# A change to a kernel

A Trainium2 kernel in raw Bass. Each change is traced through the code before it is run; then its result is given, and at the end why.

## The inputs

From the reference program:

~~~python
D_MODEL = 1024
BATCH = 1
SEQ = 512
DEPTH = 1
SB_HEADS = 16
SB_HEAD_DIM = 64
SB_WIDTH = SB_HEADS * SB_HEAD_DIM
RET_HEADS = 4
RET_QK_DIM = 256
RET_V_DIM = 2 * RET_QK_DIM
RET_QK_WIDTH = RET_HEADS * RET_QK_DIM
RET_V_WIDTH = RET_HEADS * RET_V_DIM
N_BRANCH = 2
BLOCK = 128
D_FF = -(-8 * D_MODEL // (3 * 256)) * 256
ROPE_BASE = 10000.0
EPS = 1e-6
N_MOD = 6
IN_SPLITS = (SB_WIDTH, 2 * SB_WIDTH, 3 * SB_WIDTH,
             3 * SB_WIDTH + RET_QK_WIDTH,
             3 * SB_WIDTH + 2 * RET_QK_WIDTH,
             3 * SB_WIDTH + 2 * RET_QK_WIDTH + RET_V_WIDTH,
             3 * SB_WIDTH + 2 * RET_QK_WIDTH + 2 * RET_V_WIDTH)
IN_WIDTH = 3 * SB_WIDTH + 2 * RET_QK_WIDTH + 2 * RET_V_WIDTH + N_BRANCH * D_MODEL
MEM_LEN = 256
MIX_WIDTH = D_MODEL
GDN_HEADS = 4
GDN_HEAD_DIM = 128
GDN_WIDTH = GDN_HEADS * GDN_HEAD_DIM
CFM_WIDTH = MIX_WIDTH - GDN_WIDTH
GDN_SHORT_CONV = 4
CHUNK = 64
CFM_KERNEL = 31
XATTN_HEADS = 4
D_FF_2 = 2816
FFN_CONV = 3
def setup_inputs(seed=0):
    out = dict(first_inputs(seed))
    for name, value in second_inputs(seed + 1).items():
        if name != "x":
            out[name + "_2"] = value
    return out
def setup_inputs(seed=0):
    import zlib
    import numpy as np
    out = dict(_drawn_inputs(seed))
    spreads = {}
    factors = {'g_norm1': 3.233,
     'b_branch': 8.0,
     'g_norm2': 3.221,
     'cfm_ln_b_2': 4.643,
     'ffn_conv_b_2': 3.966,
     'cfm_dw_b_2': 2.728}
    for name, (base, spread) in spreads.items():
        noise = np.random.default_rng([zlib.crc32(name.encode()), seed]).standard_normal(out[name].shape)
        drawn = base * np.exp(spread * noise) if base else spread * noise
        out[name] = jnp.asarray(drawn.astype(out[name].dtype))
    for name, factor in factors.items():
        out[name] = (out[name] * factor).astype(out[name].dtype)
    return out
~~~

## The kernel

This version passes the check below. Parts that the changes do not touch are left out, as marked.

~~~python
from contextlib import ExitStack, contextmanager
import numpy as np
import concourse.bass as bass
from concourse import mybir
F32 = mybir.dt.float32
F32R = mybir.dt.float32r
BF16 = mybir.dt.bfloat16
ALU = mybir.AluOpType
ACT = mybir.ActivationFunctionType
AX = mybir.AxisListType
P = 128
D = 1024
KT = D // P
T = 512
NB = T // P
# ... lines 16 to 44 left out
class At:
    def __init__(self, c, i=None, m=0):
        self.c, self.i, self.m = c, i, m
    def __add__(self, k):
        return At(self.c + k, self.i, self.m)
    def val(self):
        return self.c if self.i is None else self.i * self.m + self.c
    def slot(self, n):
        assert self.m % n == 0
        return self.c % n
    def div(self, n):
        assert self.m % n == 0
        return At(self.c // n, self.i, self.m // n)
class Count:
    def __init__(self, eng, sem):
        self.eng, self.sem, self.at = eng, sem, At(0)
    def own(self, ins):
        ins.then_inc(self.sem, 1)
        self.at = self.at + 1
        self.eng.wait_ge(self.sem, self.at.val())
    def next(self, n=1):
        self.at = self.at + n
        self.eng.wait_ge(self.sem, self.at.val())
    def skip(self, n=1):
        self.at = self.at + n
@contextmanager
def loop(eng, n, counts):
    start = [c.at.c for c, _ in counts]
    with eng.Fori(0, n) as i:
        for (c, per), s in zip(counts, start):
            c.at = At(s, i, per)
        yield i
        for (c, per), s in zip(counts, start):
            assert c.at.c == s + per, (str(c.sem), c.at.c - s, per)
    for (c, per), s in zip(counts, start):
        c.at = At(s + n * per)
# ... lines 81 to 85 left out
TILES = [
# ... lines 87 to 104 left out
U0, N_UNITS = starts(PHASES)
T0, _ = starts(TILES)
# ... lines 107 to 129 left out
def build_program(nc, dram):
    ctx = ExitStack()
    with ctx:
# ... lines 133 to 157 left out
        two_sums = fixed("two_sums", (P, KT + 1))
# ... lines 159 to 166 left out
        spare = fixed("spare", (P, T))
        rs_sb = spare[:]
        norm_at = at[0]
        sqacc = fixed("sqacc", (P, T))
        sqt = fixed("sqt", (P, T))
# ... lines 172 to 216 left out
        xt = [sqacc[:], sqt[:], gb[:], xt3[:]]
# ... lines 218 to 223 left out
        def product(m):
            return [sqacc[:], sqt[:], tn[:, 0, :], tn[:, 1, :], late[:, 0, :], late[:, 1, :], late[:, 2, :],
# ... lines 226 to 229 left out
        state = [spare[:], sqacc[:]]
        (memf, mem_hi, mem_lo, yv, kmt, vm, qx, px, pxt, xcols), _ = overlay(
            over, ("memf", (P, KT, MEM), F32), ("mem_hi", (P, KT, MEM), F32R), ("mem_lo", (P, KT, MEM), F32R),
            ("yv", (P, KT, T), F32), ("kmt", (P, KT, MEM), F32), ("vm", (P, 2, D), F32), ("qx", (P, KT, T), F32),
            ("px", (P, 2, NB, MEM), F32), ("pxt", (P, 2, 2 * T), F32), ("xcols", (P, 2, 3, NB), F32))
        (xo_hi, xo_lo, yv_o), _ = overlay(over, ("xo_hi", (P, KT, T), F32R), ("xo_lo", (P, KT, T), F32R),
                                          ("yv_o", (P, KT, T), F32))
        msq = bt[:, :, :].rearrange("p c n -> p (c n)")
        ht2 = sqt
        (g_hi, g_lo), _ = overlay(over, ("g_hi", (P, FT, T), F32R), ("g_lo", (P, FT, T), F32R))
        (yv2,), _ = overlay(x_at, ("yv2", (P, KT, T), F32))
        acc = ctx.enter_context(nc.psum_tensor("acc", [P, 2 * T], F32))
        aux = ctx.enter_context(nc.psum_tensor("aux", [P, 6 * T], F32))
        rs = aux[:, 5 * T:6 * T]
        def bank(t):
            b = t.slot(2)
            return acc[:, b * T:(b + 1) * T]
# ... lines 247 to 252 left out
        hi_ready, lo_ready, unit_used = sem("hi_ready"), sem("lo_ready"), sem("unit_used")
        acc_free = [sem("acc_free0"), sem("acc_free1")]
        S = {n: sem(n) for n in (
            "dve_step", "act_step", "pool_step",
            "decay_free", "decay_loaded", "consts_loaded", "x_loaded", "tables_loaded", "consts_ready", "stored",
            "ada0_loaded0", "ada0_loaded1", "ada0_loaded2", "ada0_loaded3", "ada1_loaded", "ada_used",
            "ada_ready", "c_ready_act",
            "sq_ready", "stat_ready", "root_ready", "recip_ready", "rs_ready", "res_ready", "rsq_ready", "rsq_used",
            "hs_ready", "hrecip_ready", "tap_ready", "tap_used", "normed", "norm_hi", "x_ready",
            "v_ready", "z_ready", "log_ready", "sp_ready", "sp_hi_ready", "sp_split",
            "log_a_ready", "prob_ready", "qk_hi_ready", "qk_ready", "vp_ready", "tile_done", "osb_hi_ready", "osb_ready",
            "gate_ready", "msb_ready", "qk_rot", "rv_ready", "rsc_done", "rsc_ready", "oraw_ready",
            "oprod_ready", "orh_ready", "or_ready", "merged_f", "merged_hi", "merged",
            "resid_ready", "hidden_f", "hidden_hi", "hidden",
# ... lines 267 to 281 left out
        def _(sp_):
            def load(u):
                s = u.slot(RING)
                if u.i is not None or u.c >= RING:
                    sp_.wait_ge(lo_ready, (u + (1 - RING)).val())
                if u.i is None:
                    src = dram["weights"][u.c]
                else:
                    src = dram["weights"][bass.ds(u.val(), 1), :, :].rearrange("a p n -> (a p) n")
                sp_.dma_start(raw[s][:], src).then_inc(raw_loaded[s], 16)
# ... lines 292 to 310 left out
            with sp_.Fori(0, RET_H) as i:
                for j in range(16):
                    if 6 <= j < 14:
                        n = At(2 * KT + j - 6, i, 8)
                        sp_.wait_ge(S["ada_used"], n.val())
# ... lines 316 to 332 left out
        def _(pool):
            step = Count(pool, S["pool_step"])
            rsq, used = Count(pool, S["rsq_ready"]), Count(pool, S["rsq_used"])
            def add_square(k):
# ... lines 337 to 339 left out
                if k == KT - 1:
                    pool.sem_inc(S["sq_ready"], 1)
# ... lines 342 to 345 left out
            def split_lo(u):
                s = u.slot(RING)
                pool.wait_ge(hi_ready, (u + 1).val())
# ... lines 349 to 373 left out
            pool.sem_inc(S["cf_pool"], 1)
            for j in range(RING):
                split_lo(At(U0["mix_out"] + j))
            split_units(U0["mix_out"] + RING, U0["kv"])
            for j in range(AHEAD):
                split_lo(At(U0["kv"] + j))
            rsq.skip(KT)
            used.skip(KT - 1)
# ... lines 382 to 385 left out
        def _(act):
            step = Count(act, S["act_step"])
            own = {n: Count(act, S[n]) for n in S}
            def f(out, in_, func=ACT.Copy, **kw):
                return nc.scalar.activation(out, in_, func, **kw)
            def split_hi(u):
                if u.i is None and u.c >= NU:
                    return
                s = u.slot(RING)
                act.wait_ge(raw_loaded[s], (u.div(RING).val() + 1) * 16)
                if u.i is not None or u.c >= RING:
                    act.wait_ge(unit_used, (u + (1 - RING)).val())
                f(w_hi[s][:], raw[s][:]).then_inc(hi_ready, 1)
            def root(scale):
                own["stat_ready"].next()
                own["root_ready"].own(f(rcol[:, 0:NB], rs[:, 0:NB], ACT.Sqrt, scale=scale, bias=eps[:, 0:1]))
            def roots(sums, scale, dst, done, small=0):
                step.own(f(sums, sums, ACT.Ln, scale=scale, bias=eps[:, small:small + 1]))
                done.own(f(dst, sums, ACT.Exp, scale=-0.5))
# ... lines 405 to 408 left out
                                         bias=mod[:, shift * KT + k:shift * KT + k + 1]))
            def square_tile(k):
# ... lines 411 to 416 stand in the diff
                if k >= 3:
                    own["rsq_used"].next()
                own["rsq_ready"].own(f(aux[:, (2 + k % 2) * T:(3 + k % 2) * T] if k else sqacc[:], resid[:, k, :], ACT.Square))
                if k == KT - 1:
                    own["rsq_used"].next(2)
# ... lines 422 to 426 left out
            own["rsq_used"].next(2)
# ... lines 428 to 441 left out
            def qk_tile(u, t, dst, scale):
                split_hi(u + AHEAD)
                act.wait_ge(unit_used, (u + 1).val())
                own["qk_hi_ready"].own(f(dst[:], bank(t), scale=scale))
            qk_tile(u, At(0), qt_hi, SC)
            qk_tile(u + 1, At(1), kt_hi, 1.0)
            def pair(p):
# ... lines 449 to 465 left out
                    own["tile_done"].next()
# ... lines 467 to 479 left out
                act.wait_ge(unit_used, (u + 1).val())
                step.own(f(gates[:, p, :], bank(t), ACT.Identity, bias=cols[:, C0["b_branch"] + p:C0["b_branch"] + p + 1]))
                nc.scalar.sem_inc(acc_free[t.slot(2)], 1)
# ... lines 483 to 487 left out
                    own["tile_done"].next()
                    own["osb_hi_ready"].own(f(osb_hi[:, PAIRS - 1, :], bank(At(31))))
                split_hi(At(U0["sb_out"] + n + AHEAD))
            with loop(act, RET_H, [(own["rv_ready"], 4), (own["tile_done"], 8), (own["oraw_ready"], 4),
# ... lines 492 to 496 left out
                act.wait_ge(unit_used, (u0 + 8).val())
                for b in range(NB):
                    own["rv_ready"].own(f(rv[:, b, :], aux[:, (2 + b) * T:(3 + b) * T]))
                def gate(e):
                    split_hi(u0 + 8 + e + AHEAD)
                    act.wait_ge(unit_used, (u0 + 8 + e + 1).val())
                    own["gate_ready"].own(f(gate_t[:, e % 2, :], bank(At(e)), ACT.Silu))
                    nc.scalar.sem_inc(acc_free[e % 2], 1)
# ... lines 505 to 509 left out
                for e in range(RET_VT):
                    own["tile_done"].next()
                    own["oraw_ready"].own(f(oraw[:, e, :], bank(At(e))))
                    nc.scalar.sem_inc(acc_free[e % 2], 1)
# ... lines 514 to 520 left out
                own["tile_done"].skip(4)
                for j in range(4):
                    split_hi(u0 + 12 + j + AHEAD)
            with loop(act, 2, [(own["gate_ready"], 4), (own["merged_f"], 4), (own["merged_hi"], 4)]) as i:
                for n in range(4):
                    u = At(U0["merge"] + n, i, 4)
                    split_hi(u + AHEAD)
                    act.wait_ge(unit_used, (u + 1).val())
                    own["gate_ready"].own(f(gate_t[:, n % 2, :], bank(At(n)), ACT.Sigmoid,
                                            bias=cols[:, bass.ds(i * 4 + (C0["b_branch"] + KT + n), 1)]))
                    nc.scalar.sem_inc(acc_free[n % 2], 1)
# ... lines 532 to 539 left out
            with loop(act, FT // 2, [(own["gate_ready"], 2), (own["hidden_f"], 2), (own["hidden_hi"], 2)]) as i:
                for n in range(2):
                    u, t = At(U0["ff_in"] + 2 * n, i, 4), At(2 * n)
                    split_hi(u + AHEAD)
                    act.wait_ge(unit_used, (u + 1).val())
                    own["gate_ready"].own(f(gate_t[:, n, :], bank(t), ACT.Silu))
                    nc.scalar.sem_inc(acc_free[t.slot(2)], 1)
# ... lines 547 to 560 left out
            f(sqt[:], resid[:, KT - 1, :], ACT.Square).then_inc(S["sq_ready"], 1)
# ... lines 562 to 567 left out
            def free(t):
                nc.scalar.sem_inc(acc_free[t.slot(2)], 1)
# ... lines 570 to 693 left out
            for k in range(CFM_T):
                own["cfc_ready"].next()
                own["cfsq_ready"].own(f(cfin[:, k, 0:T], cfy[:, k, :], ACT.Square))
# ... lines 697 to 699 left out
            own["stat_ready"].next()
            roots(bank(At(T0["mix_out"] + 1)), 1.0 / (CFM_T * P), bank(At(T0["mix_out"] + 1)), own["rs_ready"])
# ... lines 702 to 714 left out
            own["memsq_ready"].own(f(msq, flat(memf[:, :, :]), ACT.Square))
            own["memstat_done"].next()
            roots(aux[:, 4 * T:4 * T + MEM], 1.0 / D, aux[:, 4 * T:4 * T + MEM], own["memroot_ready"])
            for n in range(1, 5):
                split_hi(At(U0["mix_out"] + n + AHEAD))
            own["memn_ready"].next()
# ... lines 721 to 726 stand in the diff
                split_hi(u + AHEAD)
                act.wait_ge(unit_used, (u + 1).val())
                own["km_ready"].own(f(kmt[:, n, :], bank(t)[:, 0:MEM]))
                free(t)
# ... lines 731 to 753 left out
            def values_hi(h):
                for d in range(2):
                    own["tile_done"].next()
                    own["xo_hi_ready"].own(f(xo_hi[:, 2 * h + d, :], bank(At(T0["xq"] + V_AT[2 * h + d]))))
            own["tile_done"].skip(6)
# ... lines 759 to 770 left out
            split_hi(At(U0["xo"] + AHEAD))
            values_hi(1)
            turned(2)
            exps(3)
            values_hi(2)
            turned(3)
# ... lines 777 to 782 stand in the diff
                own["res_ready"].next()
                own["norm_hi"].own(f(x_hi[:, k, :], resid[:, k, :], scale=norm_g[4][:, k:k + 1]))
                own["rsq_ready"].own(f(yv_o[:, k, :], resid[:, k, :], ACT.Square))
# ... lines 786 to 790 left out
            def first_tap(m, src, n):
# ... lines 792 to 794 left out
                own["conv0_ready"].own(f(tn[:, m, :], src, ACT.Identity, scale=w, bias=b))
# ... lines 796 to 798 left out
            def hidden_half(n):
                own["conv2_ready"].next()
                own["hidden_f"].next()
                own["hidden_hi"].own(f(at_tile(g_hi, n), ht2[:]))
            def at_tile(buf, k):
                return buf[:, bass.ds(k, 1), :].rearrange("p a n -> p (a n)")
# ... lines 805 to 815 left out
            with loop(act, FT // 2 - 2, [(own["scaled"], 4), (own["conv0_ready"], 4), (own["conv2_ready"], 4),
                                         (own["silu2_ready"], 2), (own["hidden_f"], 2), (own["hidden_hi"], 2)]) as i:
                for n in range(2):
                    for m in range(2):
                        split_hi(At(U0["up"] + 12 + 2 * n + m, i, 4))
                        first_tap(m, up_bank(8 + 2 * n + m), i * 4 + (8 + 2 * n + m))
                    gate_half()
# ... lines 823 to 828 stand in the diff
            own = {n: Count(dve, S[n]) for n in S}
            step = own["dve_step"]
            V = nc.vector
            def col(name, k):
                return cols[:, bass.ds(k + C0[name], 1)]
            def free(t):
                V.sem_inc(acc_free[t.slot(2)], 1)
            def at_tile(buf, k):
                return buf[:, bass.ds(k, 1), :].rearrange("p a n -> p (a n)")
            def take_rs():
                own["rs_ready"].next()
                step.own(V.tensor_copy(rs_sb, rs))
            def evict(dst, t, end=None):
                (end or step).own(V.tensor_tensor(dst, bank(t), rs_sb, ALU.mult))
                free(t)
            dve.wait_ge(S["consts_loaded"], 48)
            sm = {n: small[:, SM0[n]:SM0[n] + P] for n, _ in SMALL}
            ready = own["consts_ready"]
            step.own(V.memset(eps[:, 0:1], EPS))
            ready.own(V.memset(eps[:, 1:2], EPS * EPS))
            ready.own(V.tensor_copy(negtri_r[:], sm["neg_tri"]))
            ready.own(V.tensor_scalar(negone_r[:], sm["ones"], -1.0, None, ALU.mult))
            ready.own(V.tensor_copy(ident_b[:], sm["ident"]))
            ready.own(V.tensor_scalar(mask_b[:], sm["keep"], -NEG, NEG, ALU.mult, ALU.add))
            ready.own(V.tensor_scalar(causal_b[:], sm["tri"], -NEG, NEG, ALU.mult, ALU.add))
            def ada(w, dst, k):
                c = c_act[:, k:k + 1]
                if k == 0:
                    return V.tensor_scalar(dst[:], w, c, None, ALU.mult)
                return V.scalar_tensor_tensor(dst[:], w, c, dst[:], ALU.mult, ALU.add)
            def invert():
                own["root_ready"].next()
                own["recip_ready"].own(V.reciprocal(rcol[:, 0:NB], rcol[:, 0:NB]))
# ... lines 862 to 944 left out
            def rotate(u, dst):
                a, b = bank(At(0)), bank(At(1))
                dve.wait_ge(unit_used, (u + 1).val())
# ... lines 948 to 950 left out
                dve.wait_ge(unit_used, (u + 2).val())
# ... lines 952 to 964 left out
            own["tile_done"].skip(PAIRS)
            own["sq_ready"].skip(1)
            with loop(dve, RET_H, [(own["recip_ready"], 1), (own["rs_ready"], 1), (step, 10 + 3 + 6 + 1 + 1 + 16), (own["qk_rot"], 2), (own["ada_used"], 8), (own["ada1_loaded"], 16 * KT),
# ... lines 968 to 982 left out
                V.sem_inc(S["decay_free"], 1)
                own["decay_free"].skip()
# ... lines 985 to 996 left out
                step.own(V.tensor_tensor(mod[:, bass.ds(i * KT + 2 * KT, KT)], aux[:, 4 * T:4 * T + KT],
                                         cols[:, bass.ds(i * KT + (C0["b_ada"] + 2 * KT), KT)], ALU.add))
                own["tile_done"].skip(RET_VT)
                take_rs()
                for n in range(KT):
                    if n % 2 == 0:
                        own["tile_done"].next()
                    else:
                        dve.wait_ge(unit_used, (u0 + 12 + n // 2 + 1).val())
                    evict(sqt[:], At(n))
                    step.own(V.tensor_tensor(pret[:, n, :], pret[:, n, :], sqt[:], ALU.add))
            step.own(V.scalar_tensor_tensor(gain2[:], mod[:, 4 * KT:5 * KT], 1.0,
                                            cols[:, C0["g_norm2"]:C0["g_norm2"] + KT], ALU.add, ALU.mult))
            with loop(dve, 2, [(step, 4), (own["gate_ready"], 4), (own["merged_f"], 4), (own["merged_hi"], 4),
                               (own["merged"], 4)]) as i:
                for n in range(4):
                    own["gate_ready"].next()
                    m = mt[:, n % 2, :]
                    step.own(V.tensor_tensor(m, gate_t[:, n % 2, :], at_tile(pret, i * 4 + n), ALU.mult))
                    own["merged_f"].own(V.tensor_tensor(m, m, at_tile(msb, i * 4 + n), ALU.add))
# ... lines 1017 to 1028 stand in the diff
                    dve.wait_ge(unit_used, At(U0["out"] + n + 1, i, 4).val())
                    residual(At(n), i * 4 + n, 2)
            V.sem_inc(S["sq_ready"], 1)
            own["sq_ready"].skip()
            invert()
            norm(gain2, mod[:, 3 * KT:4 * KT])
            with loop(dve, FT // 2, [(own["gate_ready"], 2), (own["hidden_f"], 2), (own["hidden_hi"], 2),
                                     (own["hidden"], 2)]) as i:
                for n in range(2):
                    u, t = At(U0["ff_in"] + 2 * n + 1, i, 4), At(2 * n + 1)
                    own["gate_ready"].next()
                    dve.wait_ge(unit_used, (u + 1).val())
                    own["hidden_f"].own(V.tensor_tensor(ht[:, n, :], bank(t), gate_t[:, n, :], ALU.mult))
                    free(t)
                    own["hidden_hi"].next()
                    own["hidden"].own(V.tensor_tensor(at_tile(h_lo, i * 2 + n), ht[:, n, :],
                                                      at_tile(h_hi, i * 2 + n).bitcast(F32), ALU.subtract))
            g_f = cols[:, C0["g_final"]:C0["g_final"] + KT]
            step.own(V.tensor_tensor(two_sums[:, 0:KT], g_f, g_f, ALU.mult))
            step.own(V.tensor_scalar(two_sums[:, 0:KT], two_sums[:, 0:KT], EPS, None, ALU.add))
            step.own(V.memset(two_sums[:, KT:KT + 1], 1.0))
            step.own(V.tensor_tensor(gain1[:], g_f, cols[:, C0["norm_g"]:C0["norm_g"] + KT], ALU.mult))
            for n in range(KT):
                r = resid[:, n, :]
                if n % 4 < 3:
                    own["tile_done"].next()
# ... lines 1055 to 1057 left out
                own["res_ready"].own(V.scalar_tensor_tensor(r, bank(At(n)), mod[:, 5 * KT + n:5 * KT + n + 1], r,
                                                            ALU.mult, ALU.add))
                free(At(n))
                if n == 0:
# ... lines 1062 to 1073 stand in the diff
                                                          ALU.mult, ALU.subtract))
            def param(name, k=0, n=1):
                return cols[:, C0[name] + k:C0[name] + k + n]
# ... lines 1077 to 1085 left out
            def next_residual(y, gain, x_gain):
                own["rs_ready"].next()
                own["rsq_ready"].skip(KT)
                own["rsq_used"].skip(KT - 1)
                added = aux[:, 4 * T:5 * T]
                def low(k):
# ... lines 1092 to 1094 left out
                    own["rsq_ready"].next()
                    if k:
                        own["rsq_used"].own(V.tensor_tensor(sqacc[:], sqacc[:], aux[:, (2 + k % 2) * T:(3 + k % 2) * T], ALU.add))
                for k in range(KT):
                    if y is None:
                        own["res_ready"].own(V.scalar_tensor_tensor(resid[:, k, :], resid[:, k, :], gain[:, k:k + 1], rs,
                                                                    ALU.mult, ALU.mult))
                    else:
                        step.own(V.scalar_tensor_tensor(added, y[:, k, :], gain[:, k:k + 1], rs, ALU.mult, ALU.mult))
                        own["res_ready"].own(V.tensor_tensor(resid[:, k, :], resid[:, k, :], added, ALU.add))
# ... lines 1105 to 1107 left out
                V.sem_inc(S["sq_ready"], 1)
                own["sq_ready"].skip()
                invert()
                take_rs()
            def up_residual():
                own["rs_ready"].next()
# ... lines 1114 to 1123 left out
                    own["res_ready"].own(V.tensor_tensor(resid[:, k, :], resid[:, k, :], added, ALU.add))
# ... lines 1125 to 1131 left out
                V.sem_inc(S["sq_ready"], 1)
# ... lines 1133 to 1303 left out
            def next_state(c):
                after, add = state[c % 2], aux[:, 4 * T:5 * T]
# ... lines 1306 to 1313 left out
                own["s_ready"].own(V.tensor_tensor(after, after, add, ALU.add))
# ... lines 1315 to 1332 left out
            for k in range(CFM_T):
                own["cfc_ready"].own(V.scalar_tensor_tensor(cfy[:, k, :], bank(At(T0["mix_out"])), -1.0 / (CFM_T * P),
                                                            cfy[:, k, :], ALU.mult, ALU.add))
# ... lines 1336 to 1340 left out
            own["rs_ready"].next()
            for k in range(CFM_T):
                own["cfn_ready"].own(V.scalar_tensor_tensor(cfy[:, k, :], cfy[:, k, :], param("ln_g", k),
                                                            bank(At(T0["mix_out"] + 1)), ALU.mult, ALU.mult))
                if k == 0:
                    gated_output(2)
            for k in range(CFM_T):
                own["norm_hi"].next()
                own["xc_ready"].own(V.tensor_tensor(x_lo[:, GDN_H + k, :], cfy[:, k, :], x_hi[:, GDN_H + k, :].bitcast(F32),
                                                    ALU.subtract))
                if k == 1:
# ... lines 1352 to 1377 stand in the diff
                        ins = V.scalar_tensor_tensor(memf[:, k, :], memf[:, k, :], param("mem_g", k),
                                                     aux[:, 4 * T:4 * T + MEM], ALU.mult, ALU.mult)
                        (step if k < KT - 1 else own["memn_ready"]).own(ins)
# ... lines 1381 to 1387 stand in the diff
                dve.wait_ge(unit_used, U0["xq"] + n + 1)
                evict(qx[:, n, :], At(T0["xq"] + Q_AT[n]), own["qx_ready"])
# ... lines 1390 to 1402 left out
            def out_low(h):
                for d in range(2):
                    t, k = At(T0["xq"] + V_AT[2 * h + d]), 2 * h + d
                    own["xo_hi_ready"].next()
                    own["xo_ready"].own(V.tensor_tensor(xo_lo[:, k, :], bank(t), xo_hi[:, k, :].bitcast(F32), ALU.subtract))
                    free(t)
            own["tile_done"].skip(KT)
# ... lines 1410 to 1423 left out
            out_low(1)
            row_max(3)
# ... lines 1426 to 1440 stand in the diff
                dve.wait_ge(unit_used, (u + 1).val())
                src = up_bank(n)
                own["scaled"].own(V.tensor_tensor(src, src, rs_sb, ALU.mult))
            def up_taps(n, c):
                m, src = n % 2, up_bank(n)
                own["conv0_ready"].next()
                for d in range(1, CONV_F):
                    w, y = cols[:, bass.ds(c * CONV_F + (C0["ff_conv"] + CONV_F - 1 - d), 1)], tn[:, m, d:]
                    ins = V.scalar_tensor_tensor(y, src[:, 0:T - d], w, y, ALU.mult, ALU.add)
                    (step if d < CONV_F - 1 else own["conv2_ready"]).own(ins)
                j = n if n < 6 else (n - 6) % 4
                if j < 2:
                    V.sem_inc(acc_free[j], 1)
                elif j < 4:
                    V.sem_inc(S["up_free"], 1)
# ... lines 1456 to 1463 left out
            def up_low(k):
                own["hidden_hi"].next()
                own["hidden"].own(V.tensor_tensor(at_tile(g_lo, k), ht2[:], at_tile(g_hi, k).bitcast(F32), ALU.subtract))
# ... lines 1467 to 1470 left out
            with loop(dve, FT // 2 - 3, [(step, 4), (own["scaled"], 4), (own["conv0_ready"], 4), (own["conv2_ready"], 4),
# ... lines 1472 to 1474 left out
                    up_block(4 + n, At(U0["up"] + 8 + 2 * n, i, 4), i * 4 + (8 + 2 * n))
                    up_low(i * 2 + (4 + n))
# ... lines 1477 to 1491 stand in the diff
                step.own(V.scalar_tensor_tensor(yv2[:, k, :], yv2[:, k, :], norm_g[5][:, k:k + 1], rs, ALU.mult, ALU.mult))
                own["resid_ready"].own(V.tensor_tensor(resid[:, k, :], resid[:, k, :], yv2[:, k, :], ALU.add))
        @block.tensor
        def _(pe):
            own = {n: Count(pe, S[n]) for n in S}
            M = nc.tensor.matmul
            ones = small[:, SM0["ones"]:SM0["ones"] + P]
            ident = small[:, SM0["ident"]:SM0["ident"] + P]
            def wait_bank(t):
                if t.i is not None or t.c >= 2:
                    pe.wait_ge(acc_free[t.slot(2)], t.div(2).val())
            def weights(u):
                pe.wait_ge(lo_ready, (u + 1).val())
# ... lines 1505 to 1511 left out
            def pair_tiles(u, t, hi, lo, ready):
# ... lines 1513 to 1515 left out
                for k in range(KT):
                    ready.next()
                    for j, (wh, wl) in enumerate(w):
# ... lines 1519 to 1521 left out
            def lead(phase, t0, hi, lo, ready, between=None):
                u, t = At(U0[phase]), At(t0)
                pair_tiles(u, t, hi, lo, ready)
# ... lines 1525 to 1536 left out
            def token_tiles(u, banks, hi=x_hi, lo=x_lo, ready=None):
                for j in range(4):
                    wh, wl = weights(u + j)
                    for kk in range(2):
                        k = 2 * j + kk
                        if ready:
                            ready.next()
                        for b, bk in enumerate(banks):
# ... lines 1545 to 1548 left out
            def column_sums(at_, sources, blocks=NB):
                for k, src in enumerate(sources):
                    for b in range(blocks):
                        m = M(aux[:, at_ + b:at_ + b + 1], src[:, b * P:(b + 1) * P], ones[:, 0:1],
                              start=k == 0 and b == 0, stop=k == len(sources) - 1, skip_group_check=True)
# ... lines 1554 to 1559 left out
            def stat(sources=None):
                if sources is None:
                    own["sq_ready"].next()
                column_sums(5 * T, sources or [sqacc]).then_inc(S["stat_ready"], 1)
# ... lines 1564 to 1569 stand in the diff
            def modulation(src, m=0):
                for n in range(KT):
                    at_ = 4 * T + m * KT + n
                    ins = M(aux[:, at_:at_ + 1], src[:, n * P:(n + 1) * P], ones[:, 0:1], start=True, stop=True)
# ... lines 1574 to 1577 left out
            stat()
            spread_rs()
            own["ada_used"].next(KT)
            modulation(adac0[:, 1, :], 1)
            token_tiles(At(0), (0, 1, 2, 3), ready=own["x_ready"])
# ... lines 1583 to 1589 left out
            def values(t):
# ... lines 1591 to 1597 left out
                m.then_inc(S["tile_done"], 1)
            def log_a(h):
                own["sp_split"].next()
                for j in TRI_ORDER:
                    a, w = TRI_AT[j], TRI_W[j]
                    for part in (sp_hi[h], sp_lo[h]):
                        M(zp[h][:, a:a + w], negtri_r[:], part[:, a:a + w], start=False, stop=False, skip_group_check=True)
                        for l in range(j + 1, NB):
                            b, v = TRI_AT[l], TRI_W[l]
                            M(zp[h][:, a + w - v:a + w], negone_r[:], part[:, b:b + v],
                              start=False, stop=False, skip_group_check=True)
                    m = M(zp[h][:, a:a + P], ident_b[:], mask_b[:], start=False, stop=True, skip_group_check=True)
# ... lines 1610 to 1657 left out
            with loop(pe, RET_H, [(own["qk_rot"], 2), (own["rv_ready"], 4), (own["rsc_ready"], 1), (own["sq_ready"], 1), (own["recip_ready"], 1),
# ... lines 1659 to 1674 left out
                for e in range(RET_VT):
# ... lines 1676 to 1681 left out
                    m.then_inc(S["tile_done"], 1)
# ... lines 1683 to 1688 left out
                def project(n, e):
# ... lines 1690 to 1692 left out
                    if e == RET_VT - 1:
                        m.then_inc(unit_used if n % 2 else S["tile_done"], 1)
# ... lines 1695 to 1714 left out
            def down(phase, t0, hi, lo):
# ... lines 1716 to 1718 left out
                with pe.Fori(0, 2) as i:
                    for n in range(4):
                        t = At(t0 + n, i, 4)
                        wait_bank(t)
                        for k in range(FT):
                            if n == 0 and k >= FT - 2:
                                pe.wait_ge(S["hidden"], (done + (k + 3 - FT)).val())
# ... lines 1726 to 1736 left out
                            elif k == FT - 1:
                                m.then_inc(S["tile_done"], 1)
# ... lines 1739 to 1741 left out
            def two_stats():
# ... lines 1743 to 1745 left out
                M(rs, last, sqt[:], start=False, stop=True).then_inc(S["stat_ready"], 1)
                M(aux[:, 4 * T:5 * T], one, sqacc[:], start=True, stop=False)
                M(aux[:, 4 * T:5 * T], one, sqt[:], start=False, stop=True).then_inc(S["stat_ready"], 1)
# ... lines 1749 to 1771 left out
            def mask_row(c):
                own["egr_ready"].next()
                for h in range(GDN_H):
                    m = M(aux[:, c * T + h * P:c * T + (h + 1) * P], ident_b[:], causal_b[:], start=False, stop=True,
                          skip_group_check=True)
# ... lines 1777 to 1916 left out
            def output_sums(c):
# ... lines 1918 to 1920 left out
                M(rs, ones, kdec[:, c * T:(c + 1) * T], start=True, stop=True).then_inc(S["ostat_done"], 1)
# ... lines 1922 to 1929 left out
            def channel_squares():
# ... lines 1931 to 1934 left out
                m.then_inc(S["stat_ready"], 1)
            within(0)
            for c in range(NB):
# ... lines 1938 to 1942 left out
                if c:
                    own["nwt_ready"].next()
                    own["s_ready"].next()
                    for h in range(GDN_H):
                        hh = slice(h * P, (h + 1) * P)
                        m = M(aux[:, T + h * P:T + (h + 1) * P], nwt[c % 2][:, hh], before[:, hh], start=False, stop=True,
                              skip_group_check=True)
# ... lines 1950 to 1972 left out
            mix_u = At(U0["mix_out"])
            mix_banks = [bank(mix_t), bank(mix_t + 1), aux[:, 0:T], aux[:, 2 * T:3 * T]]
            mix_w = [weights(mix_u + n) for n in range(4)]
            def gated(n, first, end, last):
                out, (wh, wl) = mix_banks[n][:, first:end], mix_w[n]
                for k in range(GDN_H):
                    M(out, wt(wh, k), x_hi[:, k, first:end], start=n != 1 and first == 0 and k == 0, stop=False,
                      skip_group_check=True)
                    M(out, wt(wh, k), x_lo[:, k, first:end], start=False, stop=False, skip_group_check=True)
                    m = M(out, wt(wl, k), x_hi[:, k, first:end], start=False, stop=last and k == GDN_H - 1,
                          skip_group_check=True)
                return m
            def channels(n, k):
                out, (wh, wl) = mix_banks[n], mix_w[n]
                M(out, wt(wh, k), x_hi[:, k, :], start=n == 1 and k == GDN_H, stop=False, skip_group_check=True)
                M(out, wt(wh, k), x_lo[:, k, :], start=False, stop=False, skip_group_check=True)
                M(out, wt(wl, k), x_hi[:, k, :], start=False, stop=False, skip_group_check=True)
            def memory_sums():
                own["memsq_ready"].next()
                for k in range(KT):
                    m = M(aux[:, 4 * T:4 * T + MEM], ones, msq[:, k * MEM:(k + 1) * MEM], start=k == 0, stop=k == KT - 1)
# ... lines 1994 to 2005 left out
            for n in range(4):
                gated(n, 0 if n == 1 else half, T, True).then_inc(unit_used, 1)
                if n == 0:
# ... lines 2009 to 2015 stand in the diff
                if n == 0:
                    spread_rs()
            token_tiles(At(U0["kv"] + 8), (0, 1), mem_hi, mem_lo)
            stat()
            token_tiles(At(U0["kv"] + 12), (2, 3), mem_hi, mem_lo)
            spread_rs()
            own["x_ready"].next(KT)
            def queries(n):
                tile(At(U0["xq"] + n), At(T0["xq"] + Q_AT[n]), x_hi, x_lo)
# ... lines 2025 to 2043 left out
            def value(h):
                own["pxt_ready"].next()
                for d in range(2):
                    t, k = At(T0["xq"] + V_AT[2 * h + d]), 2 * h + d
# ... lines 2048 to 2051 left out
                    m.then_inc(S["tile_done"], 1)
            def project(n, first, end):
                wh, wl = weights(At(U0["xo"] + n))
# ... lines 2055 to 2089 left out
            project(0, 6, 8)
            project(1, 6, 8)
            project(2, 4, 8)
# ... lines 2093 to 2099 stand in the diff
                    m = three(up_bank(n), wt(wh, k), wt(wl, k), x_hi[:, k, :], x_lo[:, k, :], k == 0, k == KT - 1)
                if end == KT:
                    m.then_inc(unit_used, 1)
            wait_bank(At(T0["up"]))
            wait_bank(At(T0["up"] + 1))
# ... lines 2105 to 2108 left out
            stat()
            up_part(4, 0, KT // 2)
            spread_rs()
# ... lines 2112 to 2118 left out
            for n in (6, 7):
                wait_bank(At(T0["up"] + n - 4))
                up_tile(n, At(U0["up"] + n))
            with loop(pe, FT // 2 - 2, [(own["up_free"], 2)]) as i:
                for n in range(8, 12):
                    if n < 10:
                        own["up_free"].next()
                    else:
# ... lines 2127 to 2133 stand in the diff
def token_units(w):
    k, n = w.shape
    return w.reshape(k // (2 * P), 2, P, n // T, T).transpose(3, 0, 2, 1, 4).reshape(-1, P, UNIT)
# ... lines 2137 to 2221 left out
def kernel(**inputs):
# ... lines 2223 to 2226 left out
    dram = {n: nc.dram_tensor(f"in_{n}", a.shape, mybir.dt.from_np(a.dtype), kind="ExternalInput").ap()
            for n, a in arrays.items()}
    dram["out"] = nc.dram_tensor("out", (P, KT, T), F32, kind="ExternalOutput").ap()
# ... lines 2230 to 2233 left out
~~~

## The check

Each version is built for the chip and then run in the instruction-level simulator with its race detector on. The run must end, and the outputs must be finite and agree with the reference within bounds. A version can fail by a data race, a semaphore race, a deadlock, NaN or inf, wrong values, a read of memory that it has not written, or a refusal by the build. The simulator fills memory that was never written with NaN and refuses most reads of bytes that still belong to an earlier tile.

## Change 1, to the kernel above

~~~diff
--- before.py
+++ after.py
@@ -411,6 +411,9 @@
                 if k >= 3:
                     own["rsq_used"].next()
                 own["rsq_ready"].own(f(tn[:, k % 2, :] if k else sqacc[:], resid[:, k, :], ACT.Square))
+            def last_square(src, u):
+                act.wait_ge(unit_used, u)
+                f(sqt[:], src, ACT.Square).then_inc(S["sq_ready"], 1)
             def scaled_tile(k, gain):
                 own["res_ready"].next()
                 own["norm_hi"].own(f(x_hi[:, k, :], resid[:, k, :], scale=gain[:, k:k + 1]))
@@ -721,6 +724,7 @@
             own["mem_hi_ready"].own(f(mem_hi[:], memf[:]))
             for n in range(5, 8):
                 split_hi(At(U0["mix_out"] + n + AHEAD))
+            last_square(bank(At(T0["mix_out"] + 5)), U0["mix_out"] + 8)
             root(1.0 / D)
             for n in range(KT):
                 u, t = At(U0["kv"] + n), At(T0["kv"] + n)
@@ -777,6 +781,7 @@
             values_hi(3)
             for n in range(1, 8):
                 split_hi(At(U0["xo"] + n + AHEAD))
+            last_square(bank(At(T0["xo"] + 3)), U0["xo"] + 8)
             split_hi(At(U0["up"] + AHEAD))
             root(1.0 / D)
             for k in range(KT):
@@ -823,6 +828,7 @@
                     hidden_half(i * 2 + (4 + n))
             for u in range(U0["down"] + 1, U0["down"] + 24):
                 split_hi(At(u + AHEAD))
+            last_square(bank(At(T0["down"] + 7)), U0["down"] + 24)
             root(1.0 / D)
         @block.vector
         def _(dve):
@@ -1017,12 +1023,13 @@
                     own["merged_hi"].next()
                     own["merged"].own(V.tensor_tensor(at_tile(m_lo, i * 4 + n), m,
                                                       at_tile(m_hi, i * 4 + n).bitcast(F32), ALU.subtract))
+            squares = aux[:, 4 * T:5 * T]
             def residual(t, k, gate, last=None):
                 r = at_tile(resid, k)
                 step.own(V.scalar_tensor_tensor(r, bank(t), mod[:, bass.ds(k + gate * KT, 1)], r, ALU.mult, ALU.add))
                 free(t)
-                step.own(V.tensor_tensor(sqt[:], r, r, ALU.mult))
-                step.own(V.tensor_tensor(sqacc[:], sqacc[:], sqt[:], ALU.add))
+                step.own(V.tensor_tensor(squares, r, r, ALU.mult))
+                step.own(V.tensor_tensor(sqacc[:], sqacc[:], squares, ALU.add))
             step.own(V.memset(sqacc[:], 0.0))
             with loop(dve, 2, [(step, 12)]) as i:
                 for n in range(4):
@@ -1062,12 +1069,12 @@
                     step.own(V.tensor_tensor(sqacc[:], r, r, ALU.mult))
                     step.own(V.tensor_scalar(spare[:], sqacc[:], two_sums[:, 0:1], None, ALU.mult))
                 elif not last:
-                    step.own(V.tensor_tensor(sqt[:], r, r, ALU.mult))
-                    step.own(V.scalar_tensor_tensor(spare[:], sqt[:], two_sums[:, n:n + 1], spare[:], ALU.mult, ALU.add))
+                    step.own(V.tensor_tensor(squares, r, r, ALU.mult))
+                    step.own(V.scalar_tensor_tensor(spare[:], squares, two_sums[:, n:n + 1], spare[:], ALU.mult, ALU.add))
                     if n < KT - 2:
-                        step.own(V.tensor_tensor(sqacc[:], sqacc[:], sqt[:], ALU.add))
+                        step.own(V.tensor_tensor(sqacc[:], sqacc[:], squares, ALU.add))
                     else:
-                        V.tensor_tensor(sqacc[:], sqacc[:], sqt[:], ALU.add).then_inc(S["sq_ready"], 1)
+                        V.tensor_tensor(sqacc[:], sqacc[:], squares, ALU.add).then_inc(S["sq_ready"], 1)
                         own["sq_ready"].skip(2)
                 own["norm_hi"].next()
                 own["x_ready"].own(V.scalar_tensor_tensor(x_lo[:, n, :], r, gain1[:, n:n + 1], x_hi[:, n, :].bitcast(F32),
@@ -1352,26 +1359,30 @@
                     output_low(2)
             gated_output(3)
             output_low(3)
-            def sublayer_tile(t, dst):
-                step.own(V.tensor_copy(dst, bank(t)))
-                free(t)
-                step.own(V.tensor_tensor(sqt[:], dst, dst, ALU.mult))
-                step.own(V.tensor_tensor(sqacc[:], sqacc[:], sqt[:], ALU.add))
-            def end_squares():
-                V.sem_inc(S["sq_ready"], 1)
-                own["sq_ready"].skip()
-            step.own(V.memset(sqacc[:], 0.0))
-            def sublayer_sums(dst):
-                step.own(V.tensor_tensor(sqt[:], dst, dst, ALU.mult))
-                step.own(V.tensor_tensor(sqacc[:], sqacc[:], sqt[:], ALU.add))
+            def sublayer_tile(n, src, dst, home, t=None):
+                if n == KT - 1:
+                    own["sq_ready"].next(2)
+                    step.own(V.tensor_copy(dst, src))
+                else:
+                    step.own(V.tensor_copy(dst, src))
+                    step.own(V.tensor_tensor(home, src, dst, ALU.mult))
+                if t is not None:
+                    free(t)
+                if n == 0:
+                    step.own(V.tensor_copy(sqacc[:], home))
+                elif n < KT - 1:
+                    step.own(V.tensor_tensor(sqacc[:], sqacc[:], home, ALU.add))
+                if n == KT - 2:
+                    V.sem_inc(S["sq_ready"], 1)
             for n in range(KT):
-                dve.wait_ge(unit_used, U0["mix_out"] + n + 1)
+                if n < KT - 1:
+                    dve.wait_ge(unit_used, U0["mix_out"] + n + 1)
                 if n in (2, 3):
                     b = (0, 2)[n - 2]
-                    step.own(V.tensor_copy(yv[:, n, :], aux[:, b * T:(b + 1) * T]))
-                    sublayer_sums(yv[:, n, :])
+                    sublayer_tile(n, aux[:, b * T:(b + 1) * T], yv[:, n, :], aux[:, 3 * T:4 * T])
                 else:
-                    sublayer_tile(At(T0["mix_out"] + (n if n < 2 else n - 2)), yv[:, n, :])
+                    t = At(T0["mix_out"] + (n if n < 2 else n - 2))
+                    sublayer_tile(n, bank(t), yv[:, n, :], aux[:, 3 * T:4 * T], t)
                 if n == 0:
                     own["memroot_ready"].next()
                     for k in range(KT):
@@ -1381,7 +1392,6 @@
                 elif n == 5:
                     own["mem_hi_ready"].next()
                     own["mem_ready"].own(V.tensor_tensor(mem_lo[:], memf[:], mem_hi[:].bitcast(F32), ALU.subtract))
-            end_squares()
             invert()
             next_residual(yv, norm_g[1], norm_g[2])
             def queries(n):
@@ -1426,15 +1436,14 @@
             normalize(3)
             out_low(2)
             out_low(3)
-            step.own(V.memset(sqacc[:], 0.0))
             for n in range(KT):
-                dve.wait_ge(unit_used, U0["xo"] + n + 1)
+                if n < KT - 1:
+                    dve.wait_ge(unit_used, U0["xo"] + n + 1)
                 if n < 4:
-                    step.own(V.tensor_copy(yv_o[:, n, :], aux[:, n * T:(n + 1) * T]))
-                    sublayer_sums(yv_o[:, n, :])
+                    sublayer_tile(n, aux[:, n * T:(n + 1) * T], yv_o[:, n, :], squares)
                 else:
-                    sublayer_tile(At(T0["xo"] + n - 4), yv_o[:, n, :])
-            end_squares()
+                    t = At(T0["xo"] + n - 4)
+                    sublayer_tile(n, bank(t), yv_o[:, n, :], squares, t)
             invert()
             up_residual()
             def up_scaled(n, u):
@@ -1477,15 +1486,13 @@
             for n in range(FT - 2, FT):
                 up_block(n, At(U0["up"] + 2 * n), 2 * n, ahead=n < FT - 1)
                 up_low(n)
-            step.own(V.memset(sqacc[:], 0.0))
-            with loop(dve, 2, [(step, 12), (own["tile_done"], 3)]) as i:
-                for n in range(4):
-                    if n < 3:
-                        own["tile_done"].next()
-                    else:
-                        dve.wait_ge(unit_used, At(U0["down"] + 12, i, 12).val())
-                    sublayer_tile(At(T0["down"] + n, i, 4), at_tile(yv2, i * 4 + n))
-            end_squares()
+            for n in range(KT):
+                if n % 4 < 3:
+                    own["tile_done"].next()
+                elif n < KT - 1:
+                    dve.wait_ge(unit_used, U0["down"] + 12 * (n // 4 + 1))
+                t = At(T0["down"] + n)
+                sublayer_tile(n, bank(t), yv2[:, n, :], squares, t)
             invert()
             own["rs_ready"].next()
             for k in range(KT):
@@ -1564,6 +1571,13 @@
             def spread_rs():
                 own["recip_ready"].next()
                 spread(5 * T, 0).then_inc(S["rs_ready"], 1)
+            def two_part_stat():
+                for k, src in enumerate((sqacc, sqt)):
+                    own["sq_ready"].next()
+                    for b in range(NB):
+                        m = M(aux[:, 5 * T + b:5 * T + b + 1], src[:, b * P:(b + 1) * P], ones[:, 0:1],
+                              start=k == 0 and b == 0, stop=k == 1, skip_group_check=True)
+                m.then_inc(S["stat_ready"], 1)
             def stat_spread():
                 stat()
                 spread_rs()
@@ -2009,7 +2023,7 @@
                     memory_sums()
             for n in range(4, 8):
                 tile(mix_u + n, mix_t + (n - 2), x_hi, x_lo)
-            stat()
+            two_part_stat()
             own["mem_ready"].next()
             for n in range(KT):
                 tile(At(U0["kv"] + n), At(T0["kv"] + n), mem_hi, mem_lo, width=MEM)
@@ -2093,7 +2107,8 @@
             project(3, 4, 8)
             for n in range(4, KT):
                 tile(At(U0["xo"] + n), At(T0["xo"] + n - 4), xo_hi, xo_lo)
-            stat_spread()
+            two_part_stat()
+            spread_rs()
             def up_part(n, first, end):
                 wh, wl = weights(At(U0["up"] + n))
                 for k in range(first, end):
@@ -2127,7 +2142,8 @@
                         wait_bank(At(T0["up"] + n - 6, i, 2))
                     up_tile(n, At(U0["up"] + n, i, 4))
             down("down", T0["down"], g_hi, g_lo)
-            stat_spread()
+            two_part_stat()
+            spread_rs()
 def feature_units(w):
     k, n = w.shape
     return w.reshape(k // P, P, n // P, P).transpose(2, 1, 0, 3).reshape(n // P, P, k)
~~~

### Trace

1. Hunks in order.
- ACT gains `last_square(src, u)`: waits `unit_used`, squares a PSUM bank into `sqt`, increments `sq_ready`.
- ACT calls it after the `mix_out` splits, after the `xo` splits and after the `down` splits, each before `root`.
- DVE `residual` and the final-norm loop keep squares in `squares = aux[:, 4T:5T]` instead of `sqt`.
- DVE `sublayer_tile` is rewritten. `end_squares`, `sublayer_sums` and the memsets go. The `mix_out` loop uses `aux[:, 3T:4T]` as home.
- The `xo` loop and the unrolled `down` loop use `squares`.
- PE gains `two_part_stat`, which replaces `stat` at three places.

2. Operand legality. `V.tensor_tensor(squares, r, r)` reads SBUF twice and writes fp32 PSUM. `V.tensor_tensor(home, src, dst, ALU.mult)` has `src` in PSUM and `dst` in SBUF. `sqacc + squares` and `scalar_tensor_tensor(spare, squares, ..., spare)` each have one PSUM tensor. The Trainium skill's PSUM page allows one PSUM tensor input per VectorE instruction and 4-byte writes. All are legal. ACT reads a PSUM bank and writes `sqt` in SBUF, also legal.

3. Step counts. `residual` still makes three `step.own` calls, so 4 trips give 12, matching `loop(dve, 2, [(step, 12)])`. The old `down` loop carried 12 steps and 3 `tile_done`. The unrolled form needs no constant, and `Count` advances `tile_done` by 3 for n=0..2 and 3 for n=4..6. For n=3 the wait is `U0["down"] + 12`, equal to the old first trip. These close.

4. Bank 4 as scratch. In the final-norm loop the last DVE add carries `.then_inc(S["sq_ready"], 1)`. `two_stats` writes `aux[:, 4T:5T]` afterwards. Its opening lines, 1743 to 1745, are left out, so its exact wait is unseen. In `mix_out`, home is bank 3 and the `mix_banks` are `acc` and aux 0 and 2; `memory_sums` is in bank 4. No printed line there puts PE in bank 3. In `xo`, tiles 0 to 3 are in aux 0 to 3 and the scratch is bank 4. The `up_part(4, ...)` matmuls come only after `two_part_stat`. Nothing printed collides.

5. First write of `sqacc`. The memset is gone. For n=0, `step.own(V.tensor_copy(sqacc[:], home))` writes all of it from the product just waited for, and n=1..6 add. Seven tiles are covered, and tile 7 is ACT's. The sum is complete: PE accumulates `sqacc` with k=0 and `sqt` with k=1. `start` is set only at k=0, b=0, so the bits of columns 1 to 3 are cleared once and later columns overwrite and then add. The arithmetic closes.

6. The last tile's bank. Could ACT's read and DVE's copy meet in one bank? At n=7 DVE does `own["sq_ready"].next(2)` and only then `V.tensor_copy(dst, src)`. With s the old value, it waits for s+2, which needs both DVE's own increment at n=6 and ACT's. ACT's increment sits on the activation and fires at completion. ACT itself waited for `unit_used >= U0["mix_out"] + 8`, so tile 7 is in PSUM. The free follows the copy. No collision and no cycle: DVE issues its increment before waiting, and ACT does not depend on DVE's tile 7. This closes.

7. The PE side with real values. Let `sq_ready` be s. `two_part_stat` runs:
`for k, src in enumerate((sqacc, sqt)):` then `own["sq_ready"].next()`.
So k=0 waits for s+1 and reads `sqacc`; k=1 waits for s+2 and reads `sqt`. The increments come from DVE (`V.sem_inc(S["sq_ready"], 1)` at n=6) and from ACT (`last_square`). Is DVE's always first?

8. Test of that order at `mix_out`. ACT reaches `last_square` after `own["memn_ready"].next()`, which DVE signals inside n=0, then `mem_hi`, then `split_hi` calls. Those wait only for `raw_loaded` and `unit_used`. Then comes `unit_used >= U0 + 8`. PE's tile 7 is `tile(mix_u + 7, mix_t + 5)`. Its slot was last used by `mix_t + 3`, which is n=5. DVE frees that inside `sublayer_tile(5)`, before the n=5 `sqacc` add and before all of n=6. DVE's n=6 work (copy, multiply, add, increment) therefore has no edge to PE's tile 7 or to ACT's square. If DVE is late, ACT's increment makes `sq_ready` s+1 while the n=6 add to `sqacc` is still outstanding.

9. Consequence. PE's first wait can then be met by ACT's increment, and the matmuls read `sqacc` while DVE writes it. On usual timing the 24 or so matmuls of tile 7 outlast DVE's three operations, so the value read is likely right. Timing is not an edge, however: engines are ordered only by semaphores, and this semaphore does not say which producer arrived. PE itself has no other wait on DVE between tile 7 and these matmuls.

10. Same pattern at the other sites. At `xo`, tile 7 is `bank(At(T0["xo"] + 3))`, whose slot was freed at n=5, so n=6 is again unordered. At `down`, tile 7's slot was used by tile 5, with the same result. The earlier pair of increments from DVE and ACT feeds `two_stats`, whose wait is left out. DVE's `next(2)` is sound because it needs both.

11. Reuse of `sqt`. ACT writes it after the `unit_used` of the last tile. For `down`, `ht2` is `sqt` and its last DVE read is `up_low`, whose `hidden` increment PE waits for in `down`. PE's own earlier `sqt` read is followed by `stat_ready`, which ACT awaits in `root`. This closes for the printed users.

12. Weighing. Arithmetic, banks and counts hold. The fault met first is in `two_part_stat` at `mix_out`: the wait for s+1 can be satisfied by either of two unordered increments. The read of `sqacc` behind it is the resulting data race, but the ambiguous wait comes first. A race detector should report a semaphore race on `sq_ready`; values would probably be correct otherwise.

Verdict before the run: it fails with a semaphore race (chance of passing: 14 in 100).

### Result

The version failed with a semaphore race.

~~~text
SemaphoreRace: Activation (I-2854) increments semaphore 127:sq_ready from 9 to 10 and is not ordered after PE (I-11099)'s wait for it >= 9, which can be met by DVE (I-5419) (incremented it to 9) and also by this update: on hardware the wait may pass after either.
~~~

## Trying a fix

Steps 7 to 9 found this fault. In the message, DVE (I-5419) supplies 9, PE (I-11099) waits for 9, and Activation (I-2854) supplies 10. PE must wait once for both increments before reading `sqacc` or `sqt`; the shared helper serves all three sites.

~~~diff
--- before.py
+++ after.py
@@ -1573,6 +1573,6 @@
                 spread(5 * T, 0).then_inc(S["rs_ready"], 1)
             def two_part_stat():
+                own["sq_ready"].next(2)
                 for k, src in enumerate((sqacc, sqt)):
-                    own["sq_ready"].next()
                     for b in range(NB):
                         m = M(aux[:, 5 * T + b:5 * T + b + 1], src[:, b * P:(b + 1) * P], ones[:, 0:1],
~~~

Waiting for 10 needs both increments in either order, so the sums follow the last `sqacc` add and the `sqt` write. The count still advances by two. DVE and ACT produce both without waiting for these sums, so no cycle appears. Later increments follow `stat_ready`. The remaining risk is a hidden conflict over the scratch banks or `sqt` in left-out lines; passing is likely. Chance of passing: 87 in 100.

The patched version passed the check.

The run confirms that waiting for both increments removes the race; it was not run on a chip. The patch is a cure. It gives up starting the `sqacc` sums before ACT's square into `sqt` is done. "PE must wait once for both increments" is too strong: a separate semaphore for each producer would also give PE's two waits their meaning. All three sites call the mended helper.

## Why change 1 failed

A wait that guards one operand must not be satisfiable by a different, unordered increment. The rule comes from the message. In the earlier kernel `stat()` at these places waited once, and DVE alone incremented there.

A chip is exposed too. The Trainium skill says engines synchronize only through semaphores, so PE could read `sqacc` without tile 6's square. Tile 7's matmuls probably hide this in practice (not run).

The trace in hindsight. The verdict before the run was right. Steps 7 and 8 decided it, and they hold. The result settles the order question in steps 8 and 9, but the message does not name which of the three sites was reported. Step 4 left the opening of `two_stats` open because those lines are left out. Step 9's view that the value read is likely right is a timing guess, not run. The patched version keeps the accesses cleared in steps 4 to 6 and 11, and passes. DVE's `next(2)`, which step 10 called sound, is the form of wait that PE now has.

To carry over. When a change moves part of the work behind a wait to a second engine, check whether both engines increment one semaphore that a third waits on in stages. If the increment that the first stage does not count can also meet that wait, and is ordered neither after that wait nor after the increment that it counts, the first stage does not show which operand is ready, though a wait for the full total does.
